# A change to a kernel

A Trainium2 kernel in Tile for eight cores. Each change is traced through the code before it is run; then its result is given, and at the end why.

## The inputs

From the reference program:

~~~python
D_MODEL = 1024
BATCH = 1
SEQ = 1024
DEPTH = 1
HEAD_DIM = 64
N_HEADS_A = 8
N_KV_A = 2
GQA_GROUP = N_HEADS_A // N_KV_A
N_HEADS_B = 8
WIDTH_A = N_HEADS_A * HEAD_DIM
WIDTH_B = N_HEADS_B * HEAD_DIM
KV_WIDTH_A = N_KV_A * HEAD_DIM
IN_WIDTH = WIDTH_A + 2 * KV_WIDTH_A + 3 * WIDTH_B
D_FF = 2816
CONV_WIDTH = 3
GRID_W = 64
ROPE_THETA = 10000.0
ROPE_AXIS_DIM = HEAD_DIM // 2
Q_BLOCK = 128
DIL_BLOCK = 64
DILATED_PATTERNS = ((128, 1), (512, 4), (2048, 16))
NORM_EPS = 1e-6
NEG_INF = -1e30
kernel_name = "hybrid_gqa_axialrope_dilated_alibi_convffn"
_drawn_inputs = setup_float32
def setup_float32(seed: int = 0) -> dict:
    key = jax.random.key(0)
    ks = jax.random.split(key, 16)
    f32 = jnp.float32
    def gain(k, n):
        return 1.0 + 0.05 * jax.random.normal(k, (n,), f32)
    return {
        "x": jax.random.normal(ks[0], (BATCH, SEQ, D_MODEL), f32),
        "norm1_g": gain(ks[1], D_MODEL),
        "w_in": jax.random.normal(ks[2], (D_MODEL, IN_WIDTH), f32) * D_MODEL ** -0.5,
        "qa_norm_g": gain(ks[3], HEAD_DIM),
        "ka_norm_g": gain(ks[4], HEAD_DIM),
        "qb_norm_g": gain(ks[5], HEAD_DIM),
        "kb_norm_g": gain(ks[6], HEAD_DIM),
        "outa_norm_g": gain(ks[7], WIDTH_A),
        "outb_norm_g": gain(ks[8], WIDTH_B),
        "w_out": jax.random.normal(ks[9], (WIDTH_A + WIDTH_B, D_MODEL), f32) * (WIDTH_A + WIDTH_B) ** -0.5,
        "norm2_g": gain(ks[10], D_MODEL),
        "w_up": jax.random.normal(ks[11], (D_MODEL, 2 * D_FF), f32) * D_MODEL ** -0.5,
        "conv_w": jax.random.normal(ks[12], (CONV_WIDTH, 2 * D_FF), f32) * CONV_WIDTH ** -0.5,
        "conv_b": 0.02 * jax.random.normal(ks[13], (2 * D_FF,), f32),
        "w_down": jax.random.normal(ks[14], (D_FF, D_MODEL), f32) * D_FF ** -0.5,
    }
def setup_float32(seed=0):
    import zlib
    import numpy as np
    out = dict(_drawn_inputs(seed))
    spreads = {}
    factors = {'conv_b': 4.717}
    for name, (base, spread) in spreads.items():
        noise = np.random.default_rng([zlib.crc32(name.encode()), seed]).standard_normal(out[name].shape)
        drawn = base * np.exp(spread * noise) if base else spread * noise
        out[name] = __import__('jax').numpy.asarray(drawn.astype(out[name].dtype))
    for name, factor in factors.items():
        out[name] = (out[name] * factor).astype(out[name].dtype)
    return out
def setup_inputs():
    return {k: jnp.asarray(v).astype(jnp.bfloat16) for k, v in setup_float32(0).items()}
~~~

## The kernel

This version passes the check below. Parts that the changes do not touch are left out, as marked.

~~~python
import contextlib
import numpy as np
import concourse.bass as bass
from concourse import mybir
BF = mybir.dt.bfloat16
F32 = mybir.dt.float32
I32 = mybir.dt.int32
A = mybir.AluOpType
AF = mybir.ActivationFunctionType
AX = mybir.AxisListType
ET = mybir.EngineType
EPS = 1e-6
NEG = -1e30
LIMIT = 0x41A00000
GRP = [list(range(8))]
def input_shard_spec():
    return {}
def _bf16(a):
    return np.ascontiguousarray(a.astype(mybir.dt.np(BF)))
def _tables():
    rows = 1024 // 64
    row = np.repeat(np.arange(rows, dtype=np.float32), 64)
    col = np.tile(np.arange(64, dtype=np.float32), rows)
# ... lines 24 to 26 left out
    C = np.concatenate([cr, cr, cc, cc], 1)
    S = np.concatenate([-sr, sr, -sc, sc], 1)
# ... lines 29 to 42 left out
def kernel(tc, ins, outs):
    nc = tc.nc
    V, S, G, T = nc.vector, nc.scalar, nc.gpsimd, nc.tensor
# ... lines 46 to 51 left out
    def sbp(st, name, side="left", bufs=1):
        return st.enter_context(tc.sbuf_pool(name=name, bufs=bufs, side=side, reuse_waits="tile"))
    def psp(st, name, side="left", bufs=1):
        return st.enter_context(tc.psum_pool(name=name, bufs=bufs, side=side, reuse_waits="tile"))
    with es:
        cst = sbp(es, "cst")
        wts = sbp(es, "wts")
        ident = cst.tile([128, 128], BF, name="ident")
        vecT = cst.tile([128, 4, 44], F32, name="vecT")
        taps = cst.tile([128, 11, 4, 3, 33], BF, name="taps")
        gT = cst.tile([128, 3, 8], F32, name="gT")
        blk = cst.tile([128, 128], BF, name="blk")
        onesD = cst.tile([128, 128], BF, name="onesD")
        epsc = cst.tile([128, 1], F32, name="epsc")
        send = [cst.tile([128, 8, 66 + 2 * h], BF, name=f"send{h}") for h in range(2)]
        recv = [cst.tile([128, 8, 66 + 2 * h], BF, name=f"recv{h}") for h in range(2)]
        xown = [cst.tile([128, 8, 66 + 2 * h], BF, name=f"xown{h}") for h in range(2)]
        wout = wts.tile([128, 8, 1024], BF, name="wout")
        wup = [wts.tile([128, 8, 2, 256], BF, name=f"wup{i}") for i in range(11)]
# ... lines 71 to 76 left out
        vec = att.tile([44, 4, 128], BF, name="vec")
        vg = att.tile([8, 3, 128], BF, name="vg")
        gq = p1.tile([128, 4, 64], BF, name="gq")
        gr = p1.tile([1, 4, 64], BF, name="gr")
        w_sb = p1.tile([128, 8, 6, 64], BF, name="w_sb")
        tab = p1.tile([128, 2, 8, 64], BF, name="tab")
        xT = p1.tile([128, 8, 1056], BF, name="xT")
        ropeC = p1.tile([128, 8, 2, 64], BF, name="ropeC")
        ropeS = p1.tile([128, 8, 2, 64], BF, name="ropeS")
        gsw = p1.tile([128, 2, 64], BF, name="gsw")
        ebt = att.tile([128, 640], BF, name="ebt")
        bias = att.tile([128, 640], BF, name="bias")
        def loadx(t):
            nc.sync.dma_start_transpose(
                out=xT[:, :, 16 + 128 * t : 144 + 128 * t], in_=ins["x"][0, 128 * t : 128 * t + 128, :]
            )
# ... lines 93 to 95 left out
        G.dma_start(out=ident[:], in_=d_id[:])
        G.dma_start(out=vg[0:8, 0, :], in_=ins["norm1_g"].rearrange("(j p) -> j p", p=128))
        pid = nc.sync.partition_id()
        pidv = nc.vector.partition_id()
# ... lines 100 to 104 left out
        for n in range(12):
            kk, i = n // 6, n % 6
            ks = slice(4 * kk, 4 * kk + 4)
            q, r = (nc.sync, pid) if n in (4, 5, 8, 9) else (G, pidg) if n in (6, 7) else (S, pida)
            if i == 0:
                src = wqa[:, ks, bass.ds(r * 64, 64)]
            elif i % 2:
                src = wqb[:, ks, i // 2, bass.ds(r * 64, 64)]
            else:
                src = wkv[:, ks, i // 2 - 1, bass.ds((r // 4) * 64, 64)]
            q.dma_start(out=w_sb[:, ks, i, :], in_=src)
# ... lines 116 to 135 left out
        with ea:
            qTA = att.tile([128, 1024], BF, name="qTA")
            kTA = att.tile([128, 1024], BF, name="kTA")
            qTB = att.tile([128, 1024], BF, name="qTB")
            kTB = att.tile([128, 1024], BF, name="kTB")
            vv = att.tile([128, 8, 4, 64], BF, name="vv")
            vB4 = att.tile([128, 8, 128], BF, name="vB4")
            cab = att.tile([128, 2], F32, name="cab")
            cmx = att.tile([128, 1], F32, name="cmx")
            can = att.tile([128, 2], F32, name="can")
            gmx = p1.tile([128, 4], F32, name="gmx")
            gB = p1.tile([128, 64], BF, name="gB")
            gBT = att.tile([128, 1], F32, name="gBT")
            man = lambda *e: tc.manual_schedule(engines=set(e))
            two = psp(es, "two", bufs=2)
            big = psp(ea, "big", "right", 2)
            po = psp(ea, "po", "right", 1)
            def bank():
                return two.tile([128, 512], F32, name="pt", tag="pt")
            def bankb():
                return two.tile([128, 8, 128], BF, name="ptb", tag="pt")
            def pair():
                return big.tile([128, 2, 512], F32, name="ps", tag="ps")
            def small(src, rows, n):
                ps = bankb()
                for s in range(n):
                    T.transpose(ps[:, s, 0:rows], src[0:rows, s, :], ident[0:rows, 0:rows])
                return ps[:, 0:n, 0:rows]
            def warm(n):
                ps = bank()
                for _ in range(n):
                    T.matmul(ps[:, 0:128], ident[:], ident[:], start=True, stop=True)
            kr = kTB[:].rearrange("d (m r) -> d r m", r=4)
            qr = qTB[:].rearrange("d (m r) -> d r m", r=4)
            WIN = [
# ... lines 171 to 173 left out
            mx = att.tile([128, 24], F32, name="mx")
            mxb = att.tile([128, 24], BF, name="mxb")
            rc = att.tile([128, 2, 512], F32, name="rc")
            rcb = [rc[:, i, :].bitcast(BF).rearrange("p (a b) -> p a b", a=2) for i in range(2)]
            rb = rc[0:1].rearrange("p a b -> p (a b)")
            def span(h, t):
                lo, hi = max(128 * t - 64, 512 * h, 0), min(128 * t + 192, 512 * h + 512)
                return lo, hi, lo - 128 * t + 64
            class Attention:
                def __init__(self, h, slow, o=None):
                    self.h, self.slow, self.o, self.P = h, slow, o or [None, None], {}
                    self.nB = 0
                    self.steps = [("a", 0), ("a", 1), ("a", 2), ("b1", 0), ("b2", 0), ("a", 3)]
                    if h:
                        self.steps = [("b1", 0), ("b2", 0), ("a", 0), ("a", 1), ("a", 2), ("a", 3)]
                def scores(self, n, weigh=True, split=False):
                    kind, i = self.steps[n]
                    h, slow, q0 = self.h, self.slow, 512 * self.h
                    ps = None if split else pair()
                    if slow:
                        P = rcb[n % 2]
                    else:
                        P = pap.tile([128, 2, 512], BF, name="P", tag="P")
                    self.P[n] = P
                    f = lambda ap: ap.rearrange("p a b -> p (a b)")
                    if kind == "a":
                        for u in range(2):
                            t = 2 * i + u
                            o = bank() if split else ps[:, u, :]
                            T.matmul(o[:], kTA[:, 128 * t : 128 * t + 128], qTA[:, q0 : q0 + 512], start=True, stop=True)
                            if split:
                                S.activation(P[:, u, :], o[:], AF.Exp)
                        if not split:
                            S.activation(P[:], ps[:], AF.Exp)
                    elif kind == "b1":
                        for t, bk, off in WIN[h]:
                            lo, hi, e0 = span(h, t)
                            o = ps[:, bk, off : off + hi - lo]
                            T.matmul(o, kTB[:, 128 * t : 128 * t + 128], qTB[:, lo:hi], start=True, stop=not slow)
                            if slow:
                                T.matmul(o, ident[:], bias[:, e0 : e0 + hi - lo], start=False, stop=True)
                        S.activation(f(P[:])[:, 0:960], f(ps[:])[:, 0:960], AF.Exp)
                    else:
                        e0 = 256 + 128 * (1 - h)
                        for r in range(4):
                            for a in range(2):
                                o = ps[:, r // 2, 256 * (r % 2) + 128 * a : 256 * (r % 2) + 128 * a + 128]
                                T.matmul(
                                    o, kr[:, r, 128 * a : 128 * a + 128], qr[:, r, 128 * h : 128 * h + 128], start=True, stop=not slow
                                )
                                if slow:
                                    T.matmul(o, ident[:], bias[:, e0 + 128 * a : e0 + 128 * a + 128], start=False, stop=True)
                        S.activation(P[:], ps[:], AF.Exp)
                    if weigh:
                        self.weigh(n)
                def weigh(self, n):
                    kind, h = self.steps[n][0], self.h
                    if self.slow or kind == "a":
                        return
                    P = self.P[n]
                    if kind == "b1":
                        V.tensor_tensor(
                            P[:, 0].rearrange("p (a b) -> p a b", a=2),
                            P[:, 0].rearrange("p (a b) -> p a b", a=2),
                            ebt[:, 0:256].unsqueeze(1).to_broadcast([128, 2, 256]),
                            A.mult,
                        )
                        for t, bk, off in WIN[h][2:]:
                            lo, hi, e0 = span(h, t)
                            o = P[:, bk, off : off + hi - lo]
                            V.tensor_tensor(o, o, ebt[:, e0 : e0 + hi - lo], A.mult)
                    else:
                        e0 = 256 + 128 * (1 - h)
                        g = lambda ap: ap.rearrange("p b (r c) -> p (b r) c", r=2)
                        V.tensor_tensor(g(P[:]), g(P[:]), ebt[:, e0 : e0 + 256].unsqueeze(1).to_broadcast([128, 4, 256]), A.mult)
                def to_b(self, out, lhsT, rhs):
                    self.nB += 1
                    T.matmul(out, lhsT, rhs, start=(self.nB == 1), stop=(self.nB == 13), skip_group_check=True)
                def values(self, n):
                    kind, i = self.steps[n]
                    w = 0 if kind == "a" else 1
                    if self.o[w] is None:
                        self.o[w] = po.tile([128, 512], F32, name=f"o{w}", tag=f"o{w}")
                    oA, oB = self.o
                    h, q0, P = self.h, 512 * self.h, self.P.pop(n)
                    f = lambda ap: ap.rearrange("p a d -> p (a d)")
                    if kind == "a":
                        for u in range(2):
                            t = 2 * i + u
                            T.matmul(oA[:], f(vv[:, t, 0:2, :]), P[:, u, :], start=(t == 0), stop=(t == 7))
                    elif kind == "b1":
                        for t, bk, off in WIN[h]:
                            lo, hi, _e = span(h, t)
                            self.to_b(oB[:, lo - q0 : hi - q0], f(vv[:, t, 2:4, :]), P[:, bk, off : off + hi - lo])
                    else:
                        ov = oB[:].rearrange("p (m r) -> p r m", r=4)
                        for r in range(4):
                            for a in range(2):
                                c = 256 * (r % 2) + 128 * a
                                self.to_b(ov[:, r, :], vB4[:, 2 * r + a, :], P[:, r // 2, c : c + 128])
                def all(self):
                    for n in range(6):
                        self.scores(n)
                        if n > 1:
                            self.values(n - 2)
                    self.values(4)
                    self.values(5)
            psP, qns, psTs, chain, sxs = {}, {}, {}, {}, {}
            def squares(t):
                sx = sxs[t] = wk.tile([128, 8, 128], BF, name=f"sx{t % 2}")
                xt = xT[:, :, 16 + 128 * t : 144 + 128 * t]
                if t % 2:
                    S.activation(sx[:], xt, AF.Square)
                else:
                    (G if t else V).tensor_tensor(sx[:], xt, xt, A.mult)
            def project(t, k0=0, k1=8):
                if t % 2 == 0 and k0 == 0:
                    psP[t // 2] = pair()
                ps = psP[t // 2]
                for k in range(k0, k1):
                    T.matmul(
                        ps[:, t % 2, 0:384],
                        xT[:, k, 16 + 128 * t : 144 + 128 * t],
                        w_sb[:, k].rearrange("p i c -> p (i c)"),
                        start=(k == 0),
                        stop=(k == 7),
                        skip_group_check=True,
                    )
                if k1 == 8:
                    sx = sxs.pop(t)
                    for k in range(8):
                        T.matmul(
                            ps[:, t % 2, 384:385], sx[:, k], onesD[:, 0:1], start=False, stop=(k == 7), skip_group_check=True
                        )
            def norms1(tp):
                ps = psP[tp]
                mm = wk.tile([128, 2, 5], F32, name="mm")
                e2 = wk.tile([128, 2], F32, name="e2")
                m4 = wk.tile([128, 2, 4], F32, name="m4")
                sq = wk.tile([128, 2, 256], BF, name="sq")
                r5 = wk.tile([128, 2, 5], F32, name="r5")
                S.activation(sq[:], ps[:, :, 0:256], AF.Square)
                V.tensor_scalar(mm[:, :, 4], ps[:, :, 384], EPS, None, A.add)
                V.tensor_scalar(e2[:], ps[:, :, 384], EPS, EPS * EPS, A.mult, A.add)
                V.tensor_reduce(m4[:], sq[:].rearrange("p t (h d) -> p t h d", d=64), AX.X, A.add)
                V.scalar_tensor_tensor(
                    mm[:, :, 0:4], m4[:], 1.0 / 64, e2[:].unsqueeze(2).to_broadcast([128, 2, 4]), A.mult, A.add
                )
                chain[tp] = (mm, r5)
            def norms2(tp):
                mm, r5 = chain[tp]
                S.activation(mm[:], mm[:], AF.Ln)
                S.activation(r5[:], mm[:], AF.Exp, scale=-0.5)
            def norms3(tp):
                qn = qns[tp] = wk.tile([128, 2, 2, 2, 64], BF, name="qn")
                V.tensor_tensor(
                    qn[:].rearrange("p u n a d -> p u (n a) d"),
                    psP[tp][:, :, 0:256].rearrange("p u (h d) -> p u h d", d=64),
                    chain[tp][1][:, :, 0:4].unsqueeze(3).to_broadcast([128, 2, 4, 64]),
                    A.mult,
                )
                V.tensor_tensor(
                    vv[:, 2 * tp : 2 * tp + 2, 0:4:3, :],
                    psP[tp][:, :, 256:384].rearrange("p u (h d) -> p u h d", d=64),
                    chain[tp][1][:, :, 4:5].unsqueeze(3).to_broadcast([128, 2, 2, 64]),
                    A.mult,
                )
            def norms4(tp):
                t0 = 2 * tp
                t1 = wk.tile([128, 4, 64], BF, name="t1")
                qa = qns[tp][:, :, :, 0, :].rearrange("p u n d -> p (u n) d")
                V.tensor_tensor(t1[:], qa, ropeC[:, t0 : t0 + 2].rearrange("p u n d -> p (u n) d"), A.mult)
                t2 = wk.tile([128, 4, 64], BF, name="t2")
                hv = lambda ap: ap.rearrange("p u (b h i) -> p u b h i", b=2, h=2)
                for h in range(2):
                    V.tensor_tensor(
                        hv(t2[:])[:, :, :, h, :],
                        hv(qa)[:, :, :, 1 - h, :],
                        hv(ropeS[:, t0 : t0 + 2].rearrange("p u n d -> p (u n) d"))[:, :, :, h, :],
                        A.mult,
                    )
                V.tensor_tensor(qa, t1[:], t2[:], A.add)
            def turnq(tp):
                qn = qns[tp]
                psq = po.tile([128, 512], F32, name=f"o{tp % 2}", tag=f"o{tp % 2}")[:, 0:256].bitcast(BF)
                psq = psTs["q", tp] = psq.rearrange("p (n u c) -> p n u c", n=2, u=2)
                for u in range(2):
                    for n in range(2):
                        T.transpose(psq[:, n, u, :], qn[:, u, n].rearrange("p a d -> p (a d)"), ident[:])
            def evac(tp, which, E):
                psq = psTs["q", tp]
                cs = slice(256 * tp, 256 * tp + 256)
                B = which[1] == "B"
                src = psq[64 * B : 64 * B + 64, int(which[0] == "k")].rearrange("p t c -> p (t c)")
                dst = {"kA": kTA, "kB": kTB, "qA": qTA, "qB": qTB}[which][0:64, cs]
                if which == "kB":
                    if E is S:
                        S.mul(dst, src, gBT[64:128, 0:1])
                    else:
                        E.tensor_scalar(dst, src, gBT[64:128, 0:1], None, A.mult)
                elif E is S:
                    S.copy(dst, src)
                else:
                    E.tensor_copy(dst, src)
            def bound(p):
                if p == 1:
                    V.tensor_reduce(gmx[:], gq[:], AX.X, A.max, apply_absolute_value=True)
                elif p == 2:
                    V.scalar_tensor_tensor(cab[:], gmx[:, 0:2], 64 * 1.02, gmx[:, 2:4], A.mult, A.mult)
                    V.tensor_scalar(can[:], cab[:], -1.0, None, A.mult)
                    V.tensor_reduce(cmx[:], cab[:], AX.X, A.max)
                    V.tensor_scalar(kTA[64:65, :], qTA[64:65, :], can[64:65, 0:1], None, A.mult)
                    V.tensor_scalar(kTB[64:65, :], qTB[64:65, :], can[64:65, 1:2], None, A.mult)
            def classes(a):
                pv = psTs["v", a] = bank()[:, 0:256].rearrange("p (r d) -> p r d", r=4)
                for i in range(4):
                    for r in range(4):
                        T.matmul(
                            pv[32 * i : 32 * i + 32, r, :], ident[:, r:128:4], vv[:, 4 * a + i, 3, :], start=True, stop=True,
                            tile_position=(0, 32 * i),
                        )
            def evacv(a):
                V.tensor_copy(vB4[:].rearrange("p (r a) d -> p a r d", a=2)[:, a, :, 64:128], psTs.pop(("v", a)))
            def scale_w(E, k):
                w = w_sb[:, k].rearrange("p i c -> p (i c)")
                if E is S:
                    S.mul(w, w, gT[:, 0, k : k + 1])
                else:
                    E.tensor_scalar(w, w, gT[:, 0, k : k + 1], None, A.mult)
            with man(ET.PE, ET.Activation, ET.DVE, ET.Pool):
                V.memset(onesD[:], 1.0 / 1024)
                for t, c in ((qTA, 1.0), (qTB, 1.0), (kTA, 0.0), (kTB, 0.0)):
                    V.memset(t[64:128, :], c)
                V.memset(blk[:], 0.0)
                V.memset(blk[0:64, 0:64], 1.0 / 512)
                V.memset(blk[64:128, 64:128], 1.0 / 512)
                V.memset(epsc[:], EPS)
                G.memset(vv[:, :, 1:3, :], 1.0)
                G.memset(vB4[:, :, 0:64], 1.0)
                warm(2)
                V.tensor_copy(gT[:, 0:1, :], small(vg[:, 0:1, :], 8, 1))
                warm(22)
                for k in range(4):
                    scale_w(S if k == 1 else V, k)
                project(0, 0, 4)
                warm(4)
                squares(0)
                for k in range(4, 8):
                    scale_w(S if k == 6 else V, k)
                project(0, 4, 8)
                pg = bank()
                T.matmul(pg[:, 0:256], onesD[0:1, :], gr[:].rearrange("o n d -> o (n d)"), start=True, stop=True)
                pgv = pg[:, 0:256].rearrange("p (n d) -> p n d", d=64)
# ... lines 427 to 429 left out
                gv = gq[:].rearrange("p (n two) d -> p n two d", two=2)[:, :, 0, :]
                sw = lambda ap: ap.rearrange("p n (b h i) -> p (n b) h i", b=2, h=2)
                for h in range(2):
                    V.tensor_copy(
# ... lines 434 to 439 left out
                for h in range(2):
                    G.memset(send[h][:], 0.0)
                squares(2)
                project(1)
                ps = bankb()
                T.transpose(ps[0:64, 0, :], gB[:], ident[:])
                G.dma_start(out=vg[0:8, 1, :], in_=ins["norm2_g"].rearrange("(j p) -> j p", p=128))
                G.dma_start(out=vg[0:8, 2, 0:64], in_=ins["outa_norm_g"].rearrange("(j p) -> j p", p=64))
                G.dma_start(out=vg[0:8, 2, 64:128], in_=ins["outb_norm_g"].rearrange("(j p) -> j p", p=64))
                G.dma_start(out=vec[0:44, 0:3, :], in_=ins["conv_w"].rearrange("w (j p) -> j w p", p=128))
                G.dma_start(out=vec[0:44, 3, :], in_=ins["conv_b"].rearrange("(j p) -> j p", p=128))
                for n in range(2):
                    V.tensor_tensor(ropeC[:, :, n, :], tab[:, 0], gv[:, n : n + 1, :].to_broadcast([128, 8, 64]), A.mult)
                for n in range(2):
                    V.tensor_tensor(ropeS[:, :, n, :], tab[:, 1], gsw[:, n : n + 1, :].to_broadcast([128, 8, 64]), A.mult)
                V.tensor_copy(gBT[64:128, :], ps[0:64, 0, 0:1])
                att0 = Attention(0, False)
                for p in range(1, 4):
                    norms1(p - 1)
                    squares(2 * p + 1)
                    if p < 3:
                        squares(2 * p + 2)
                    project(2 * p)
                    if p > 1:
                        turnq(p - 2)
                    norms2(p - 1)
                    if p > 1:
                        evac(p - 2, "kA", V)
                        evac(p - 2, "qA", S)
                        evac(p - 2, "qB", S)
                        evac(p - 2, "kB", S)
                    norms3(p - 1)
                    if p < 3:
                        bound(p)
                    norms4(p - 1)
                    if p == 3:
                        classes(0)
                    project(2 * p + 1)
                norms1(3)
                att0.scores(0, split=True)
                turnq(2)
                evac(2, "kA", V)
                evac(2, "kB", V)
                norms2(3)
                att0.scores(1)
                norms3(3)
                att0.scores(2, split=True)
                norms4(3)
                att0.scores(3, False)
                turnq(3)
                evac(3, "kB", V)
                evac(3, "kA", S)
                evac(2, "qA", V)
                evac(2, "qB", V)
                att0.values(0)
                cc = ec.enter_context(tc.collective(replica_groups=GRP, shared_outs=[recv[0][:], recv[1][:]], sems=2))
                att0.scores(4, False)
                evacv(0)
                att0.weigh(3)
                classes(1)
                evacv(1)
                att0.values(1)
                att0.scores(5)
                att0.values(2)
                att0.weigh(4)
                evac(3, "qB", V)
                evac(3, "qA", V)
                for h in range(2):
                    V.tensor_copy(xown[h][:], xT[:, :, bass.ds(pidv * 64 + 512 * h + 14, 66 + 2 * h)])
                creg = nc.values_load(
                    cmx[0:1, 0:1].bitcast(I32),
                    engines=[ET.PE, ET.Activation, ET.DVE],
                    skip_runtime_bounds_check_because="only compared with a constant",
                )
            eb.close()
            ffl = sbp(es, "ffl")
            wdn = ffl.tile([128, 22, 1024], BF, name="wdn")
            wd = ins["w_down"].rearrange("(j p) n -> p j n", p=128)
            for j in range(22):
                for c in range(2):
                    nc.sync.dma_start(out=wdn[:, j, 512 * c : 512 * c + 512], in_=wd[:, j, 512 * c : 512 * c + 512])
            NT = [64, 66]
            NW = [66, 68]
            x1 = [ffl.tile([128, 8, 66 + 2 * h], BF, name=f"x1{h}") for h in range(2)]
            hT = [ffl.tile([128, 8, 66 + 2 * h], BF, name=f"hT{h}") for h in range(2)]
            sq1 = ffl.tile([128, 8, 68], BF, name="sq1")
            xg = ffl.tile([128, 8, 68], BF, name="xg")
            mixn = ffl.tile([128, 8, 68], BF, name="mixn")
            rr = [ffl.tile([128, 68], BF, name=f"rr{i}") for i in range(2)]
            rf = ffl.tile([128, 68], F32, name="rf")
            def rstd(h, ps, out):
                W = NW[h]
                S.activation(rf[:, 0:W], ps[:, 0:W], AF.Ln, bias=epsc[:])
                S.activation(out[:, 0:W], rf[:, 0:W], AF.Exp, scale=-0.5)
            def gain(k):
                return lambda n: gT[:, k, :].unsqueeze(2).to_broadcast([128, 8, n])
            def tail1(h):
                W = NW[h]
                rv = recv[h][:, :, 0:W]
                E = G if h else V
                V.tensor_tensor(sq1[:, :, 0:W], rv, rv, A.mult)
                E.tensor_tensor(xg[:, :, 0:W], rv, gain(2)(W), A.mult)
                ps = bank()
                for k in range(8):
                    T.matmul(ps[:, 0:W], blk[:], sq1[:, k, 0:W], start=(k == 0), stop=(k == 7))
                rstd(h, ps, rr[0])
                V.tensor_tensor(mixn[:, :, 0:W], xg[:, :, 0:W], rr[0][:, 0:W].unsqueeze(1).to_broadcast([128, 8, W]), A.mult)
            def tail2(h, m0):
                W = NW[h]
                px = bank()
                pv = px[:, 0 : 4 * W].rearrange("p (m w) -> p m w", m=4)
                for i in range(4):
                    m = m0 + i
                    for k in range(8):
                        T.matmul(pv[:, i, :], wout[:, k, 128 * m : 128 * m + 128], mixn[:, k, 0:W], start=(k == 0), stop=(k == 7))
                V.tensor_tensor(x1[h][:, m0 : m0 + 4, 0:W], pv, xown[h][:, m0 : m0 + 4, 0:W], A.add)
                xv = x1[h][:, m0 : m0 + 4, 0:W]
                V.tensor_tensor(sq1[:, m0 : m0 + 4, 0:W], xv, xv, A.mult)
                (G if h else V).tensor_tensor(
                    xg[:, m0 : m0 + 4, 0:W], xv, gT[:, 1, m0 : m0 + 4].unsqueeze(2).to_broadcast([128, 4, W]), A.mult
                )
            def tail3(h):
                W = NW[h]
                ps = bank()
                for k in range(8):
                    T.matmul(ps[:, 0:W], onesD[:], sq1[:, k, 0:W], start=(k == 0), stop=(k == 7))
                rstd(h, ps, rr[1])
                V.tensor_tensor(hT[h][:, :, 0:W], xg[:, :, 0:W], rr[1][:, 0:W].unsqueeze(1).to_broadcast([128, 8, W]), A.mult)
            def maxima():
                V.memset(kTA[64:65, :], 1.0)
                V.memset(kTB[64:65, :], 1.0)
                for t in range(8):
                    ps = pair()
                    for u in range(2):
                        T.matmul(
                            ps[:, u, :], qTA[0:64, 128 * t : 128 * t + 128], kTA[0:64, 512 * u : 512 * u + 512], start=True, stop=True
                        )
                    V.reduce_max(mx[:, t : t + 1], ps[:].rearrange("p a b -> p (a b)"), AX.X)
                    pb = pair()
                    lo, hi = max(128 * t - 64, 0), min(128 * t + 192, 1024)
                    e0 = lo - 128 * t + 64
                    n = hi - lo
                    T.matmul(pb[:, 0, 0:n], qTB[0:64, 128 * t : 128 * t + 128], kTB[0:64, lo:hi], start=True, stop=False)
                    T.matmul(pb[:, 0, 0:n], ident[:], bias[:, e0 : e0 + n], start=False, stop=True)
                    r, a = t // 2, t % 2
                    T.matmul(pb[:, 1, 0:256], qr[0:64, r, 128 * a : 128 * a + 128], kr[0:64, r, :], start=True, stop=False)
                    for b in range(2):
                        i = 1 - (b - a)
                        T.matmul(
                            pb[:, 1, 128 * b : 128 * b + 128],
                            ident[:],
                            bias[:, 256 + 128 * i : 384 + 128 * i],
                            start=False,
                            stop=True,
                        )
                    V.reduce_max(mx[:, 8 + t : 9 + t], pb[:, 0, 0:n], AX.X)
                    V.reduce_max(mx[:, 16 + t : 17 + t], pb[:, 1, 0:256], AX.X)
                V.tensor_copy(mxb[:], mx[:])
                rows = []
                for i in range(3):
                    pr = pair()
                    row = pr[0:1].rearrange("p a b -> p (a b)")
                    for t in range(8):
                        T.matmul(row[:, 128 * t : 128 * t + 128], mxb[:, 8 * i + t : 8 * i + t + 1], ident[:], start=True, stop=True)
                    if i == 0:
                        S.mul(qTA[64:65, :], row, -1.0)
                    elif i == 1:
                        S.copy(rb, row)
                    else:
                        rv = rb.rearrange("o (m r) -> o r m", r=4)
                        V.tensor_tensor(rv, rv, row.rearrange("o (r m) -> o r m", r=4), A.max)
                        S.mul(qTB[64:65, :], rb, -1.0)
            def divide(h, o, which):
                ol, oo = ((64, 0), (0, 64))[which]
                dst = rc[oo : oo + 64, which, :]
                S.activation(dst, o[which][ol : ol + 64, :], AF.Ln)
                S.activation(dst, dst, AF.Exp, scale=-1.0)
                V.tensor_tensor(
                    send[h][oo : oo + 64, :, 2:66],
                    o[which][oo : oo + 64, :].rearrange("p (t c) -> p t c", c=64),
                    dst.rearrange("p (t c) -> p t c", c=64),
                    A.mult,
                )
            def halo(h):
                s = send[h]
                V.tensor_copy(s[:, 1:8, 0:2], s[:, 0:7, 64:66])
                if h:
                    V.tensor_copy(s[:, 0, 0:2], send[0][:, 7, 64:66])
                    V.tensor_copy(s[:, 0:7, 66:68], s[:, 1:8, 2:4])
            def exchange(h):
                inc = cc.remote_dma_broadcast_einops(
                    recv[h][:], send[h][:], remote_sem=cc.sems[h], rearrange="R p S f -> S p R f"
                )
                cc.wait_inc(cc.sems[h], inc, acquire=[recv[h][:]])
            at = Attention(1, False)
            with man(ET.PE, ET.Activation, ET.DVE):
                at.scores(0)
                att0.values(3)
                att0.values(4)
                att0.values(5)
                with tc.If(creg > LIMIT, preferred_fallthrough_block=False):
                    maxima()
                    Attention(0, True, att0.o).all()
                divide(0, att0.o, 1)
                divide(0, att0.o, 0)
                at.scores(1, False)
                halo(0)
                exchange(0)
                at.weigh(1)
                V.tensor_copy(gT[:, 1:3, :], small(vg[:, 1:3, :], 8, 2))
                V.tensor_copy(vecT[:], small(vec[:], 44, 4))
                at.scores(2)
                at.values(0)
                at.scores(3)
                at.values(1)
                at.scores(4)
                at.values(2)
                at.scores(5)
                tail1(0)
                at.values(3)
                at.values(4)
                at.values(5)
                with tc.If(creg > LIMIT, preferred_fallthrough_block=False):
                    Attention(1, True, at.o).all()
                divide(1, at.o, 1)
                tail2(0, 0)
                tail2(0, 4)
                divide(1, at.o, 0)
                halo(1)
                exchange(1)
                tail3(0)
            for w in range(3):
                for g in range(2):
                    for j in range(2):
                        G.tensor_copy(
                            taps[:, :, 2 * g + j, w, :],
                            vecT[:, w, 22 * g + j : 22 * g + 22 : 2].unsqueeze(2).to_broadcast([128, 11, 33]),
                        )
        ec.close()
        ffr = sbp(es, "ffr", "right")
        fw = sbp(es, "fw", "right", 2)
        fc = sbp(es, "fc", "right", 12)
        fg = sbp(es, "fg", "right", 4)
        act = [ffr.tile([128, 22, 64 + 2 * h], BF, name=f"act{h}") for h in range(2)]
        yT = ffr.tile([128, 8, 66], BF, name="yT")
        osb = [ffr.tile([66, 1024], BF, name=f"osb{h}") for h in range(2)]
        pu = psp(es, "pu", "right", 3)
        pd = psp(es, "pd", "right", 1)
        held = {}
        half = []
        def add2():
            if half:
                h, i, c, m = half.pop()
                b = 22 + 2 * i
                if (i < 10) if h == 0 else (i in (7, 8)):
                    V.tensor_tensor(c[:], c[:], m[:, :, 2, :], A.add)
                    G.tensor_tensor(
                        c[:, 2:4], c[:, 2:4], vecT[:, 3, b : b + 2].unsqueeze(2).to_broadcast([128, 2, NT[h]]), A.add
                    )
                else:
                    V.tensor_tensor(c[:, 0:2], c[:, 0:2], m[:, 0:2, 2, :], A.add)
                    for j in range(2):
                        V.scalar_tensor_tensor(
                            c[:, 2 + j], m[:, 2 + j, 2, :], vecT[:, 3, b + j : b + j + 1], c[:, 2 + j], A.add, A.add
                        )
        def up(h, i):
            W, n = NW[h], NT[h]
            ps = pu.tile([128, 512], F32, name="pu", tag="pu")
            pv = ps[:, 0 : 4 * W].rearrange("p (c w) -> p c w", c=4)
            raw = h == 0 and i < 2
            src = xg if raw else hT[h]
            for g in range(2):
                for j in range(2):
# ... lines 713 to 720 left out
            u = fw.tile([128, 4, W], BF, name="u", tag="u")
            if raw:
                V.tensor_tensor(u[:], pv, rr[1][:, 0:W].unsqueeze(1).to_broadcast([128, 4, W]), A.mult)
            else:
                S.copy(u[:], pv)
            m = fw.tile([128, 4, 3, n], BF, name="m", tag="m")
# ... lines 727 to 729 left out
            V.tensor_tensor(
                m[:].rearrange("p c t (r n) -> p c t r n", r=2),
                win,
                taps[:, i, :, :, 0:q].unsqueeze(3).to_broadcast([128, 4, 3, 2, q]),
                A.mult,
            )
            add2()
            c = fc.tile([128, 4, n], BF, name="c", tag="c")
# ... lines 738 to 740 left out
        def glu(h, i):
            n = NT[h]
            c = held.pop((h, i))
            ge = fg.tile([128, 2, n], BF, name="ge", tag="ge")
            for j in range(2):
                b = 2 * i + j
                S.activation(ge[:, j], c[:, j], AF.Gelu_apprx_tanh, bias=vecT[:, 3, b : b + 1])
            G.tensor_tensor(act[h][:, 2 * i : 2 * i + 2, :], c[:, 2:4], ge[:], A.mult)
        d0 = pd.tile([128, 8, 64], F32, name="d0")
        d1 = [pd.tile([128, 512], F32, name=f"d1{i}") for i in range(2)]
        dv = [[d0[:, m, :] for m in range(8)], [d1[m // 4][:, 66 * (m % 4) : 66 * (m % 4) + 66] for m in range(8)]]
        def down(h, j, m0=0, m1=8):
            for m in range(m0, m1):
                first = j == 0 and (m == 0 or (h == 1 and m == 4))
                T.matmul(
                    dv[h][m], wdn[:, j, 128 * m : 128 * m + 128], act[h][:, j, :], start=first, stop=(j == 21), skip_group_check=True
                )
        def rows(h, m0, m1):
            n = NT[h]
            src = d0[:, m0:m1, :] if h == 0 else d1[m0 // 4][:, 0:264].rearrange("p (m w) -> p m w", m=4)[:, m0 % 4 : (m1 - 1) % 4 + 1]
            V.tensor_tensor(yT[:, m0:m1, 0:n], src, x1[h][:, m0:m1, 1 : 1 + n], A.add)
        def cols(h, m0, m1):
            n = NT[h]
            ps = bankb()
            w = 128 * (m1 - m0)
            for m in range(m0, m1):
                T.transpose(ps[0:n, m - m0, :], yT[:, m, 0:n], ident[:])
            dst, src = osb[h][0:n, 128 * m0 : 128 * m1], ps[0:n].rearrange("p m c -> p (m c)")[:, 0:w]
            if m0:
                V.tensor_copy(dst, src)
            else:
                S.copy(dst, src)
        M = (ET.PE, ET.Activation, ET.DVE, ET.Pool)
        out = outs[0][0]
        pend = []
        def step(h, i, glus, keep=0):
            up(h, i)
            for _ in range(glus):
                if len(pend) > keep:
                    glu(*pend.pop(0))
            pend.append((h, i))
        with man(*M):
            for i in range(11):
                step(0, i, 0 if i < 9 else 2)
                if i == 4:
                    tail1(1)
                if i in (6, 7):
                    tail2(1, 4 * (i - 6))
                if i == 8:
                    tail3(1)
            for i in range(3):
                step(1, i, 2)
                if i:
                    for j in range(4 * i - 4, 4 * i):
                        down(0, j)
        all0 = wout[0:64]
        all1 = [wup[c][0:66].rearrange("p k g n -> p k (g n)") for c in range(3)]
        with tc.collective(replica_groups=GRP, shared_outs=[all0] + all1, sems=4) as c2, man(*M):
            def gather(dst, src, i):
                inc = c2.remote_dma_broadcast_einops(dst, src, remote_sem=c2.sems[i], repeat="R p f -> S p R f")
                c2.wait_inc(c2.sems[i], inc, acquire=[dst])
            for i in range(3, 11):
                if i == 7:
                    rows(0, 0, 4)
                    rows(0, 4, 8)
                step(1, i, 2, int(i > 6))
                for j in range(4 * i - 4, min(4 * i, 22)):
                    down(0, j)
# ... lines 809 to 819 left out
            def finish(c, m0, m1):
                cols(1, m0, m1)
                cs = slice(128 * m0, 128 * m1)
                dst = all1[c][:, :, 0 : 128 * (m1 - m0)]
                gather(dst, osb[1][0:66, cs], 1 + c)
                nc.sync.dma_start(out=out[512:1024, cs].rearrange("(r p) d -> p r d", p=64), in_=dst[1:65])
                nc.sync.dma_start(out=out[511:512, cs], in_=dst[0:1, 0, :])
            for j in range(18):
                down(1, j, 4, 8)
# ... lines 829 to 841 left out
~~~

## The check

Each version is built for the chip and then run in the instruction-level simulator with its race detector on. The run must end, and the outputs must be finite and agree with the reference within bounds. A version can fail by a data race, a semaphore race, a deadlock, NaN or inf, wrong values, a read of memory that it has not written, or a refusal by the build. The simulator fills memory that was never written with NaN and refuses most reads of bytes that still belong to an earlier tile. Tile gives a tile its slot at its first write; tiles of one tag take their slots in the order in which the code first writes them, while other ready work may be reordered; a deadlock over slots is found when the kernel is built. The race detector takes semaphore waits and drains, with what follows from them, as order. Queue order serves between TensorE's matmuls and transposes, except in the row-tile case below; on another engine it does not order a compute instruction's write after an earlier compute instruction's read, whatever the distance. It also counts as data races, when nothing orders them, two engines on one PSUM bank and 32-partition quadrant, reads included; two matmuls from different row tiles of one tiling mode into one bank and quadrant; and two Pool instructions in which different Q7 cores both read or both write the same 16 partitions, the cores being counted from each operand's start partition. A wait on an engine's compute instruction covers its earlier compute instructions. Most reads of SBUF or PSUM bytes last written under another tensor's name are refused, padding included.

## Change 1, to the kernel above

~~~diff
--- before.py
+++ after.py
@@ -453,6 +453,13 @@
                 for n in range(2):
                     V.tensor_tensor(ropeS[:, :, n, :], tab[:, 1], gsw[:, n : n + 1, :].to_broadcast([128, 8, 64]), A.mult)
                 V.tensor_copy(gBT[64:128, :], ps[0:64, 0, 0:1])
+                def spread(w):
+                    for g in range(2):
+                        for j in range(2):
+                            G.tensor_copy(
+                                taps[:, :, 2 * g + j, w, :],
+                                vecT[:, w, 22 * g + j : 22 * g + 22 : 2].unsqueeze(2).to_broadcast([128, 11, 33]),
+                            )
                 att0 = Attention(0, False)
                 for p in range(1, 4):
                     norms1(p - 1)
@@ -462,18 +469,20 @@
                     project(2 * p)
                     if p > 1:
                         turnq(p - 2)
+                    if p == 3:
+                        classes(0)
                     norms2(p - 1)
                     if p > 1:
                         evac(p - 2, "kA", V)
                         evac(p - 2, "qA", S)
                         evac(p - 2, "qB", S)
                         evac(p - 2, "kB", S)
+                    if p == 3:
+                        evacv(0)
                     norms3(p - 1)
                     if p < 3:
                         bound(p)
                     norms4(p - 1)
-                    if p == 3:
-                        classes(0)
                     project(2 * p + 1)
                 norms1(3)
                 att0.scores(0, split=True)
@@ -491,10 +500,9 @@
                 evac(3, "kA", S)
                 evac(2, "qA", V)
                 evac(2, "qB", V)
-                att0.values(0)
                 cc = ec.enter_context(tc.collective(replica_groups=GRP, shared_outs=[recv[0][:], recv[1][:]], sems=2))
                 att0.scores(4, False)
-                evacv(0)
+                att0.values(0)
                 att0.weigh(3)
                 classes(1)
                 evacv(1)
@@ -504,6 +512,10 @@
                 att0.weigh(4)
                 evac(3, "qB", V)
                 evac(3, "qA", V)
+                V.tensor_copy(gT[:, 1:3, :], small(vg[:, 1:3, :], 8, 2))
+                V.tensor_copy(vecT[:], small(vec[:], 44, 4))
+                spread(0)
+                spread(1)
                 for h in range(2):
                     V.tensor_copy(xown[h][:], xT[:, :, bass.ds(pidv * 64 + 512 * h + 14, 66 + 2 * h)])
                 creg = nc.values_load(
@@ -533,17 +545,18 @@
                 S.activation(out[:, 0:W], rf[:, 0:W], AF.Exp, scale=-0.5)
             def gain(k):
                 return lambda n: gT[:, k, :].unsqueeze(2).to_broadcast([128, 8, n])
-            def tail1(h):
+            def tail1(h, parts=(0, 1)):
                 W = NW[h]
                 rv = recv[h][:, :, 0:W]
-                E = G if h else V
-                V.tensor_tensor(sq1[:, :, 0:W], rv, rv, A.mult)
-                E.tensor_tensor(xg[:, :, 0:W], rv, gain(2)(W), A.mult)
-                ps = bank()
-                for k in range(8):
-                    T.matmul(ps[:, 0:W], blk[:], sq1[:, k, 0:W], start=(k == 0), stop=(k == 7))
-                rstd(h, ps, rr[0])
-                V.tensor_tensor(mixn[:, :, 0:W], xg[:, :, 0:W], rr[0][:, 0:W].unsqueeze(1).to_broadcast([128, 8, W]), A.mult)
+                if 0 in parts:
+                    V.tensor_tensor(sq1[:, :, 0:W], rv, rv, A.mult)
+                    (G if h else V).tensor_tensor(xg[:, :, 0:W], rv, gain(2)(W), A.mult)
+                if 1 in parts:
+                    ps = bank()
+                    for k in range(8):
+                        T.matmul(ps[:, 0:W], blk[:], sq1[:, k, 0:W], start=(k == 0), stop=(k == 7))
+                    rstd(h, ps, rr[0])
+                    V.tensor_tensor(mixn[:, :, 0:W], xg[:, :, 0:W], rr[0][:, 0:W].unsqueeze(1).to_broadcast([128, 8, W]), A.mult)
             def tail2(h, m0):
                 W = NW[h]
                 px = bank()
@@ -555,7 +568,7 @@
                 V.tensor_tensor(x1[h][:, m0 : m0 + 4, 0:W], pv, xown[h][:, m0 : m0 + 4, 0:W], A.add)
                 xv = x1[h][:, m0 : m0 + 4, 0:W]
                 V.tensor_tensor(sq1[:, m0 : m0 + 4, 0:W], xv, xv, A.mult)
-                (G if h else V).tensor_tensor(
+                G.tensor_tensor(
                     xg[:, m0 : m0 + 4, 0:W], xv, gT[:, 1, m0 : m0 + 4].unsqueeze(2).to_broadcast([128, 4, W]), A.mult
                 )
             def tail3(h):
@@ -609,17 +622,19 @@
                         rv = rb.rearrange("o (m r) -> o r m", r=4)
                         V.tensor_tensor(rv, rv, row.rearrange("o (r m) -> o r m", r=4), A.max)
                         S.mul(qTB[64:65, :], rb, -1.0)
-            def divide(h, o, which):
-                ol, oo = ((64, 0), (0, 64))[which]
-                dst = rc[oo : oo + 64, which, :]
-                S.activation(dst, o[which][ol : ol + 64, :], AF.Ln)
-                S.activation(dst, dst, AF.Exp, scale=-1.0)
-                V.tensor_tensor(
-                    send[h][oo : oo + 64, :, 2:66],
-                    o[which][oo : oo + 64, :].rearrange("p (t c) -> p t c", c=64),
-                    dst.rearrange("p (t c) -> p t c", c=64),
-                    A.mult,
-                )
+            def divide(h, o, *parts):
+                at_ = lambda w: slice(64 - 64 * w, 128 - 64 * w)
+                for w in parts:
+                    S.activation(rc[at_(w), w, :], o[w][at_(1 - w), :], AF.Ln)
+                for w in parts:
+                    S.activation(rc[at_(w), w, :], rc[at_(w), w, :], AF.Exp, scale=-1.0)
+                for w in parts:
+                    V.tensor_tensor(
+                        send[h][at_(w), :, 2:66],
+                        o[w][at_(w), :].rearrange("p (t c) -> p t c", c=64),
+                        rc[at_(w), w, :].rearrange("p (t c) -> p t c", c=64),
+                        A.mult,
+                    )
             def halo(h):
                 s = send[h]
                 V.tensor_copy(s[:, 1:8, 0:2], s[:, 0:7, 64:66])
@@ -636,45 +651,38 @@
                 at.scores(0)
                 att0.values(3)
                 att0.values(4)
+                at.scores(1, False)
                 att0.values(5)
+                divide(0, att0.o, 1, 0)
                 with tc.If(creg > LIMIT, preferred_fallthrough_block=False):
                     maxima()
                     Attention(0, True, att0.o).all()
-                divide(0, att0.o, 1)
-                divide(0, att0.o, 0)
-                at.scores(1, False)
+                    divide(0, att0.o, 1, 0)
                 halo(0)
                 exchange(0)
                 at.weigh(1)
-                V.tensor_copy(gT[:, 1:3, :], small(vg[:, 1:3, :], 8, 2))
-                V.tensor_copy(vecT[:], small(vec[:], 44, 4))
                 at.scores(2)
                 at.values(0)
                 at.scores(3)
                 at.values(1)
                 at.scores(4)
+                divide(1, at.o, 1)
                 at.values(2)
                 at.scores(5)
                 tail1(0)
                 at.values(3)
                 at.values(4)
                 at.values(5)
+                divide(1, at.o, 0)
                 with tc.If(creg > LIMIT, preferred_fallthrough_block=False):
                     Attention(1, True, at.o).all()
-                divide(1, at.o, 1)
+                    divide(1, at.o, 1, 0)
+                halo(1)
+                exchange(1)
                 tail2(0, 0)
                 tail2(0, 4)
-                divide(1, at.o, 0)
-                halo(1)
-                exchange(1)
                 tail3(0)
-            for w in range(3):
-                for g in range(2):
-                    for j in range(2):
-                        G.tensor_copy(
-                            taps[:, :, 2 * g + j, w, :],
-                            vecT[:, w, 22 * g + j : 22 * g + 22 : 2].unsqueeze(2).to_broadcast([128, 11, 33]),
-                        )
+            spread(2)
         ec.close()
         ffr = sbp(es, "ffr", "right")
         fw = sbp(es, "fw", "right", 2)
@@ -781,12 +789,14 @@
             pend.append((h, i))
         with man(*M):
             for i in range(11):
-                step(0, i, 0 if i < 9 else 2)
-                if i == 4:
-                    tail1(1)
-                if i in (6, 7):
-                    tail2(1, 4 * (i - 6))
-                if i == 8:
+                step(0, i, 0 if i < 8 else 2)
+                if i == 2:
+                    tail1(1, (0,))
+                if i == 3:
+                    tail1(1, (1,))
+                if i in (4, 5):
+                    tail2(1, 4 * (i - 4))
+                if i == 6:
                     tail3(1)
             for i in range(3):
                 step(1, i, 2)
~~~

### Trace

1. Hunks in order.
 - `spread(w)` is defined: four Pool copies from `vecT` into `taps[..., w, :]`.
 - `classes(0)` moves before `norms2(2)`, and `evacv(0)` before `norms3(2)`: tag `pt`, `vB4`.
 - `att0.values(0)` moves behind `att0.scores(4, False)`: tags `P`, `ps`, `o0`.
 - The `gT[:, 1:3, :]` and `vecT` fills and `spread(0)`, `spread(1)` move into the first scheduled block.
 - `tail1` gains `parts`; `tail2` puts its `xg` product always on Pool.
 - `divide` is rewritten with `at_` and `*parts`: `rc`, `send`, PSUM `o0`, `o1`.
 - The second block reorders scores, divides, the `If` bodies and `exchange(1)`; only `spread(2)` stays at its end.
 - The up loop runs `glu` from i = 8 and the h = 1 tails from i = 2 to 6.

2. Does `classes(0)` read finished values? It reads `vv[:, i, 3, :]` for i = 0..3. Those are written by `norms3(0)` at p = 1 and `norms3(1)` at p = 2, both ahead of p = 3. Its PSUM tile has tag `pt`, and `evacv(0)` releases it with no other `bank()` call in between. The copy goes to `vB4[..., 64:128]`, while the Pool memset covers `0:64`. Nothing here blocks or overlaps.

3. Can `att0.values(0)` after `scores(4, False)` starve a slot? P tiles 0 to 4 are now live together. The depth of `pap` is in omitted lines. Suppose it were four: the ACT write of P4 would wait for `values(0)`, which is PE work. PE reaches it after the matmuls of `scores(4)`, and those write a `ps` pair and need no P tile. `values(0)` needs only P0, already written by the exponentials of `scores(0)`. So no cycle arises. Its accumulator takes tag `o0`, last used by `turnq(2)`, whose readers `evac(2, "kA", V)`, `evac(2, "kB", V)`, `evac(2, "qA", V)` and `evac(2, "qB", V)` precede it.

4. Who writes `vecT` before `spread`? `V.tensor_copy(vecT[:], small(vec[:], 44, 4))` stands immediately before the first call, and `vec[0:44, ...]` is filled by the two Pool DMAs earlier in that block. The view `22 * g + j : 22 * g + 22 : 2` gives 11 columns, matching `[128, 11, 33]`. Pool reads and writes SBUF only here, always from partition 0, so each core keeps to its own partitions. `spread(2)` fills the third tap. All three w are covered.

5. Can the earlier `tail1(1, (0,))` overwrite `xg` while `up` still needs it? Only `raw = h == 0 and i < 2` selects `xg`. The call comes after `step(0, 2, 0)`, so the reads at i = 0 and 1 come earlier in the code. Part 1 follows at i = 3, `tail2` at 4 and 5, `tail3` at 6: each consumes what the preceding part wrote. The Pool product in `tail2` reads `x1` and `gT`, both in SBUF, so it is legal. Tile adds the cross-engine waits.

6. Do the `glu` counts still close? Eight chunks are pending before i = 8. Steps 8, 9 and 10 remove six and add three, leaving five. Steps (1,0), (1,1), (1,2) remove six and add three: two remain. Step (1,3) removes both, so chunk (0,10) is done by then, and `down(0, 20)` comes only at i = 6. At most eight or nine `c` tiles are held, against 12 buffers.

7. Now the rewritten `divide`. The old line is `ol, oo = ((64, 0), (0, 64))[which]`: for 0, denominators start at partition 64 and numerators at 0; for 1, denominators start at 0 and numerators at 64. The new line is `at_ = lambda w: slice(64 - 64 * w, 128 - 64 * w)`. So `at_(0)` is 64:128 and `at_(1)` is 0:64. The first loop is `S.activation(rc[at_(w), w, :], o[w][at_(1 - w), :], AF.Ln)`. For w = 0 it takes Ln of `o[0][0:64]`; for w = 1, Ln of `o[1][64:128]`. Both halves are the opposite of the old ones. Is the old or the new assignment the right one?

8. The operand layout decides. `norms3` writes projected values to `vv[:, ..., 0:4:3, :]`, that is slots 0 and 3, and `G.memset(vv[:, :, 1:3, :], 1.0)` puts ones in slots 1 and 2. For kind "a" the stationary operand is `f(vv[:, t, 0:2, :])`: columns 0..63 are values, 64..127 ones. By the Trainium skill's page on TensorE, a matmul computes `lhsT.T @ rhs`, so `o[0][0:64]` holds weighted value sums and `o[0][64:128]` the sums of exponentials. For B, `f(vv[:, t, 2:4, :])` and `vB4` (ones in 0:64, values in 64:128) put sums in `o[1][0:64]` and values in `o[1][64:128]`. The old choice matches the layout. The new code takes Ln of the weighted values in both cases.

9. What are those values? They are signed: projections of normal `x` through normal `w_in`, averaged with positive weights. With 64 channels by 512 queries, negative entries are plentiful. Ln of a negative number has no finite real value, so NaN is expected in `rc`. The second loop, `AF.Exp, scale=-1.0`, keeps NaN, and the product carries it into `send[0]`. The Trainium skill does not say what ScalarE's table returns for Ln below zero. If it were finite, the result would still be a sum divided by a value, so wrong.

10. Does a later write undo it? Inside `tc.If(creg > LIMIT, ...)` the same `divide` runs with the same slices, so neither branch corrects it. `send[0]` goes through `halo(0)` and `exchange(0)` to `recv[0]`, then `tail1(0)`. The `blk` matmul sums squares over a half of partitions, so NaN spreads within each token. The h = 1 path is the same.

11. Could the reordering around it fail first? `divide(1, at.o, 1)` stands after `at.values(1)`: `b1` gives five matmuls if `WIN[1]` mirrors the total 13 in `stop=(self.nB == 13)`, `b2` gives eight, so B is complete. `divide(0, att0.o, 1, 0)` follows `att0.values(5)`. `at.scores(1, False)` takes a `ps` pair whose predecessor is drained by its exponential. DVE reads one PSUM input and one SBUF input at the same start partition, which is legal.

12. Weighing: moved reads, slots and pool counts close on printed lines. The swapped halves in `at_` are met on every schedule and every core, at the first `divide`. The forecast is NaN appearing on the way to the output; wrong finite values are the lesser alternative, depending only on how Ln treats negatives.

Verdict before the run: it produces NaN or inf (chance of passing: 2 in 100).

### Result

The version produced NaN or inf.

~~~text
concourse.bass_interp.WorkerFailure: Worker process crashed during simulation: 1 (exit code 1), 2 (exit code 1), 3 (exit code 1), 4 (exit code 1), 5 (exit code 1), 6 (exit code 1), 7 (exit code 1), 8 (exit code 1)
Worker 1 raised bass_rust.NonfiniteError: dt.float32@o1_861_set+32768:[[512, 64], [1, 512]]_acted has 16190 nan elements, 49.407958984375%
(The other workers' errors are in this exception's `raised`, and on stderr.)
~~~

## Trying a fix

Step 7 found it: `at_` names the opposite halves. The message's `o1_861_set+32768`, 64 rows of 512, is `o[1][64:128]`, signed B values under `AF.Ln` in `divide(0, att0.o, 1, 0)`; 16190 of its 32768 results are NaN. `at_(0)` must be 0:64.

~~~diff
--- before.py
+++ after.py
@@ -624,5 +624,5 @@
                         S.mul(qTB[64:65, :], rb, -1.0)
             def divide(h, o, *parts):
-                at_ = lambda w: slice(64 - 64 * w, 128 - 64 * w)
+                at_ = lambda w: slice(64 * w, 64 * w + 64)
                 for w in parts:
                     S.activation(rc[at_(w), w, :], o[w][at_(1 - w), :], AF.Ln)
~~~

`at_(w)` now equals the old `oo` and `at_(1 - w)` the old `ol`, so Ln reads the positive sums and `send` gets the value rows, in all calls including those in the `If` bodies. No tile or count changes. What remains is the rest of change 1, which the NaN may have hidden: the depth of `pap` is unprinted, and the moved exchange and Pool products have not yet run. They trace clean on printed lines. Chance of passing: 88 in 100.

The patched version passed the check.

The pass confirms that `slice(64 * w, 64 * w + 64)` cures the fault: Ln, `rc`, `send` and numerator take the right halves in the simulator; no run was made on a chip. Nothing of change 1 is given up and no order is added. The moved hunks passed only together, so none is proven alone, and nothing printed shows whether the check entered the `If` bodies.

## Why change 1 failed

The deciding rule is Ln's domain: it may be given only positive values, in `divide` the sums of exponentials, and not the weighted values, which are signed. It comes from mathematics; which half holds which comes from the ones and values in `vv` and `vB4`. Before the change the pairs `((64, 0), (0, 64))[which]` protected these lines, naming the sums' half and the values' half explicitly.

A chip would be harmed too: whatever its table returns for a negative Ln, `send` would receive sums scaled by a function of the values, in the wrong partitions (not run).

The trace in hindsight. Steps 7 and 8 decided it and hold: the slices were evaluated for both w and set against the layout of `vv`, `vB4` and the old pairs. The run settles the doubt left in step 9 as far as the simulator goes: Ln of a signed half gives NaN there. What a chip's table returns stays open. The spread through `blk` in step 10 was not reached, since the run stopped at the activation. Step 3 rested on a supposed depth of `pap`, and step 11 on `WIN[1]`, both in left-out lines; the patched version contains the same reorderings and passed.

To carry over. When a lookup of partition halves is replaced by a formula, evaluate it for every index and compare it with which half of the PSUM tile holds the sums and which the signed values, before trusting a Ln on it.
